# A change to a kernel

A Trainium2 kernel in raw Bass. Each change is traced through the code before it is run; then its result is given, and at the end why.

## The inputs

From the reference program:

~~~python
D_MODEL = 1024
BATCH = 1
SEQ = 256
DEPTH = 1
CHUNK = 64
N_META = 16
N_HEADS = 8
HEAD_DIM = 64
V_HEAD_DIM = 2 * HEAD_DIM
ATT_QK = N_HEADS * 2 * HEAD_DIM
ATT_V = N_HEADS * V_HEAD_DIM
CONV_CH = D_MODEL
CONV_K = 31
D_FF = 2816
FFN_CONV_K = 3
QB = 128
NEG_INF = -1e30
IN_COLS = 2 * ATT_QK + ATT_V + 2 * CONV_CH + 2 * D_MODEL
N_MEM = 256
EPS = 1e-6
NEG = -1e30
A_HEADS = 16
A_HEAD_DIM = 64
A_WIDTH = A_HEADS * A_HEAD_DIM
MOBA_BLOCK = 256
MOBA_TOPK = 3
MOBA_Q_CHUNK = 32
ROPE_THETA = 10000.0
B_HEADS = 8
B_KEY_DIM = 128
B_VAL_DIM = D_MODEL // B_HEADS
B_KEY_WIDTH = B_HEADS * B_KEY_DIM
B_VAL_WIDTH = B_HEADS * B_VAL_DIM
HGRN_CHUNK = 64
X_HEADS = 4
X_HEAD_DIM = D_MODEL // X_HEADS
FFN_HIDDEN = ((8 * D_MODEL + 3 * 256 - 1) // (3 * 256)) * 256
IN_WIDTHS = (A_WIDTH, A_WIDTH, A_WIDTH, B_KEY_WIDTH, B_KEY_WIDTH, B_VAL_WIDTH, B_VAL_WIDTH, D_MODEL, D_MODEL)
IN_WIDTH = A_WIDTH * 3 + B_KEY_WIDTH * 2 + B_VAL_WIDTH * 2 + D_MODEL * 2
def setup_inputs(seed=0):
    out = dict(first_inputs(seed))
    for name, value in second_inputs(seed + 1).items():
        if name != "x":
            out[name + "_2"] = value
    return out
def setup_inputs(seed=0):
    import zlib
    import numpy as np
    out = dict(_drawn_inputs(seed))
    spreads = {}
    factors = {'lambda_k1': 3.355,
     'lambda_q2': 3.542,
     'conv_dw_b': 3.691,
     'conv_ln_b': 6.857,
     'ffn_dw_b': 3.499,
     'norm_mix_g_2': 5.071,
     'hgrn_lb_logits_2': 3.103,
     'hgrn_norm_g_2': 8.0,
     'norm_x_g_2': 8.0,
     'norm_mem_g_2': 8.0,
     'norm_ffn_g_2': 16.42,
     'final_norm_g_2': 7.768}
    for name, (base, spread) in spreads.items():
        noise = np.random.default_rng([zlib.crc32(name.encode()), seed]).standard_normal(out[name].shape)
        drawn = base * np.exp(spread * noise) if base else spread * noise
        out[name] = __import__('jax').numpy.asarray(drawn.astype(out[name].dtype))
    for name, factor in factors.items():
        out[name] = (out[name] * factor).astype(out[name].dtype)
    return out
~~~

## The kernel

This version passes the check below. Parts that the changes do not touch are left out, as marked.

~~~python
from contextlib import ExitStack
import concourse.bass as bass
from concourse import mybir
F32 = mybir.dt.float32
F32R = mybir.dt.float32r
I32 = mybir.dt.int32
ALU = mybir.AluOpType
ACT = mybir.ActivationFunctionType
AX = mybir.AxisListType.X
P = 128
D = 1024
KB = D // P
# ... lines 13 to 17 left out
TQ = T1 - Q0
# ... lines 19 to 25 left out
LAMBDA_INIT = 0.8 - 0.6
MAGIC = 1.5 * 2.0 ** 23
TWO_PI = (6.28125, 0.0019350051879882812, 3.0199159819e-07)
PI_IN = 3.1415925
LEVELS = (64, 32, 16, 8, 4, 2, 1)
RING = 8
KEY_SCALE = 0.5 * P ** -0.5
# ... lines 33 to 40 stand in the diff
    ("norm_mix_g_2", KB), ("lb_logits", 2 * KB), ("hgrn_norm_g_2", KB), ("norm_x_g_2", KB), ("norm_mem_g_2", KB),
    ("norm_ffn_g_2", KB), ("final_norm_g_2", KB), ("lambdas", 4 * HD), ("ones", P), ("ident", P), ("rotate", P),
    ("inv_freq", 1), ("eps6", 1), ("eps5", 1), ("causal", P), ("level_masks", len(LEVELS) * P),
]
WIDTH = dict(TABLE)
AT = {}
TABLE_W = 0
# ... lines 48 to 50 left out
PHASES = [
    ("heads1", 4, (0, 1, 2, 3, 0, 1, 2, 3), (2,) * 8),
    ("mem_v", 1, (0, 1, 2, 3), (2,) * 4),
# ... lines 54 to 71 left out
SPLIT = ("heads1", "mem_v", "up1", "up1_end", "down1", "down1_end", "forget", "heads2", "mix_out2", "cross_q", "up2", "up2_end", "down2", "down2_end")
# ... lines 73 to 76 left out
BANKS = {"heads1": (0, 1, 2) * 5 + (1,), "mem_v": (0, 1, 2, 0, 1, 2, 0, 1), "heads2": (0, 1) * 8}
CONV_BANK = 3
DOWN_BANK = 4
class Stream:
# ... lines 81 to 108 left out
    def done(self, phase, i, t):
        _, done, _, _, _, _, tiles, _ = self.at[phase]
        return i * sum(tiles) + (done + t + 1)
    def bank(self, phase, t):
        return self.at[phase][7][t]
    def before(self, phase, i, t):
        _, _, _, used, _, _, _, banks = self.at[phase]
# ... lines 116 to 122 stand in the diff
BODY = {}
BODY[('tensor', 'heads1')] = {'kv_ready': 1, 'bank_read4': 4, 'probs_ready': 4, 'bank_read6': 4, 'bank_read7': 4}
BODY[('tensor', 'heads2')] = {'bank_read7': 4, 'khs_ready': 2, 'level_ready': 16, 'bank_read2': 2, 'bank_read3': 4, 'bank_read4': 4, 'probs_ready': 4, 'bank_read5': 4, 'bank_read6': 2}
BODY[('scalar', 'heads1')] = {'bank_full4': 4, 'max_ready': 4, 'probs_ready': 4, 'bank_full6': 4, 'bank_full7': 4}
BODY[('scalar', 'up1')] = {'act_ready0': 2, 'tap0': 8, 'gate_act': 4, 'act_ready1': 2}
BODY[('scalar', 'up2')] = {'gate_act': 4}
BODY[('scalar', 'heads2')] = {'bank_full7': 4, 'diff_ready': 14, 'level_ready': 16, 'bank_full4': 4, 'max_ready': 8, 'bank_full3': 4, 'bank_full5': 4, 'bank_full6': 4}
BODY[('vector', 'heads1')] = {'bank_full4': 4, 'dve_step': 79, 'bank_read4': 4, 'bank_full6': 4, 'conv_ready': 2}
BODY[('vector', 'up1')] = {'tap0': 8, 'dve_step': 8, 'gate_act': 4}
# ... lines 132 to 137 stand in the diff
class Tally:
    def __init__(self, engine):
        self.engine, self.base, self.inside, self.i, self.body = engine, {}, {}, None, {}
    def before(self, sem, k=1):
        v = self.now(sem)
        (self.base if self.i is None else self.inside)[sem.name] = \
            (self.base if self.i is None else self.inside).get(sem.name, 0 if self.i is not None else credit(sem.name)) + k
        return v
    def next(self, sem, k=1):
        self.before(sem, k)
        return self.now(sem)
    def now(self, sem, but=0):
        v = self.base.get(sem.name, credit(sem.name)) - but
        if self.i is not None:
            v = self.i * self.body.get(sem.name, 0) + (v + self.inside.get(sem.name, 0))
        return v
    def enter(self, loop, i):
        self.i, self.loop, self.inside = i, loop, {}
        self.body = BODY.get((self.engine, loop), {})
    def leave(self, iters):
        check_body(self.engine, self.loop, self.inside, self.body)
        for name, k in self.inside.items():
            self.base[name] = self.base.get(name, credit(name)) + iters * k
        self.i = None
def check_body(engine, loop, found, stated):
    assert found == stated, (engine, loop, found)
def hold(eng, sem, value):
    if not (isinstance(value, int) and value <= 0):
        eng.wait_ge(sem, value)
def blocks_kernel(nc, a):
    ctx = ExitStack()
    with ctx:
# ... lines 170 to 175 left out
        def sem(name):
            return ctx.enter_context(nc.semaphore(name))
# ... lines 178 to 181 left out
        xT = sb("xT", [P, KB, T1])
        sq = sb("sq", [P, KB, T1])
# ... lines 184 to 186 left out
        conv = sb("conv", [P, KB, TQ])
        branch = sb("branch", [P, 3 * KB, TQ])
# ... lines 189 to 192 left out
        rinv = sb("rinv", [P, T1])
        small = sb("small", [P, 96])
        parts = rounded("parts", [P, RING - HIGH, KB * CW], "ring", HIGH * KB * CW)
        x_high = rounded("x_high", [P, KB, T1], "xT")
        x_low = rounded("x_low", [P, KB, TQ], "glu")
        act_high = rounded("act_high", [P, FT, SEQ], "act")
        act_low = rounded("act_low", [P, FT, TQ], "branch")
# ... lines 200 to 205 left out
        ps = ctx.enter_context(nc.psum_tensor("ps", [P, 8, 512], F32))
# ... lines 207 to 219 left out
        ones, ident = col("ones", 0, P), col("ident", 0, P)
# ... lines 221 to 240 left out
        mem = carve(actf, 0, KB, SEQ)
        att_root = carve(actf, 2048, 2, 4 * TQ)
        vM = carve(actf, 4608, D)
        bT = conv_f = conv[:, :, :].rearrange("p a b -> p (a b)")
# ... lines 245 to 247 left out
        attf = branch[:, :, :].rearrange("p a b -> p (a b)")[:, 2 * KB * TQ:3 * KB * TQ]
# ... lines 249 to 252 left out
        sqf = sq[:, :, :].rearrange("p a b -> p (a b)")
# ... lines 254 to 288 left out
        table_in, res_in, mem_in, pos_in, out_sent = (sem(n) for n in ("table_in", "res_in", "mem_in", "pos_in", "out_sent"))
        landed = [sem(f"chunk_landed{s}") for s in range(RING)]
        tile_done = sem("tile_done")
        tile_read = [sem(f"tile_read{b}") for b in range(4)]
        bank_full = {b: sem(f"bank_full{b}") for b in range(2, 8)}
        bank_read = {b: sem(f"bank_read{b}") for b in range(2, 8)}
        dve_step, act_step, pool_step = sem("dve_step"), sem("act_step"), sem("pool_step")
        consts_ready = sem("consts_ready")
        squared, rooted, normed = sem("squared"), sem("rooted"), sem("normed")
        added, summed = sem("added"), sem("summed")
# ... lines 299 to 305 stand in the diff
        mixed = sem("mixed")
        tap0, gate_act = sem("tap0"), sem("gate_act")
        act_ready = [sem("act_ready0"), sem("act_ready1")]
        forget_ready, log_ready, cum_ready, lb_exp = sem("forget_ready"), sem("log_ready"), sem("cum_ready"), sem("lb_exp")
        angle_ready, rope_ready = sem("angle_ready"), sem("rope_ready")
        diff_ready, decay_ready, level_ready, khs_ready = (sem(n) for n in ("diff_ready", "decay_ready", "level_ready", "khs_ready"))
        hgrn_ready, tanh_ready = sem("hgrn_ready"), sem("tanh_ready")
        split_high, split_low = sem("split_high"), [sem("split_low0"), sem("split_low1")]
        x_high_ready, x_low_ready, hidden_high, hidden_low = (sem(n) for n in ("x_high_ready", "x_low_ready", "hidden_high", "hidden_low"))
        place_waited, diff_waited = sem("place_waited"), sem("diff_waited")
# ... lines 316 to 322 left out
            slot, p = STREAM.at[phase][5][c % len(STREAM.at[phase][5])], STREAM.parity(phase, c)
            cols = slice(half * HALF_CHUNK, (half + 1) * HALF_CHUNK)
            eng.wait_ge(split_high, STREAM.split(phase, i, c) * 2 - half)
            eng.tensor_tensor(parts[:, LOW - HIGH + p, cols], ring[:, slot, cols], parts[:, p, cols].bitcast(F32), ALU.subtract)\
               .then_inc(split_low[half], 1)
        block = ctx.enter_context(nc.Block())
        @block.sync
# ... lines 330 to 336 stand in the diff
                first, _, _, _, _, slots, _, _ = STREAM.at[phase]
                for sem_, value in free:
                    sp.wait_ge(sem_, value)
                sp.dma_start(ring[:, slots[c], :], a["weights"][i * len(slots) + (first + c)]).then_inc(landed[slots[c]], 16)
            def used(phase, i, c):
                if phase in SPLIT:
                    return [(split_low[0], STREAM.split(phase, i, c)), (split_low[1], STREAM.split(phase, i, c))]
# ... lines 344 to 346 left out
            for phase, iters, slots, tiles in PHASES:
                for c in range(len(slots)):
                    load(phase, 0, c, last[slots[c]])
                    if phase == "heads1" and c == 3:
                        sp.dma_start(mem[:, :, :], a["mem"]).then_inc(mem_in, 16)
                    last[slots[c]] = used(phase, 0, c)
                if iters > 1:
                    with sp.Fori(1, iters) as i:
# ... lines 355 to 370 left out
            sp.dma_start(a["out"], xT[:, :, 0:SEQ]).then_inc(out_sent, 16)
            sp.wait_ge(out_sent, 16)
        @block.tensor
        def _(pe):
            n = Tally("tensor")
            def tile(phase, i, t, moving, width, ready=None):
                b, c, e = STREAM.bank(phase, t), t // 2, t % 2
                slot = STREAM.at[phase][5][c]
                hold(pe, tile_read[b], STREAM.before(phase, i, t))
# ... lines 380 to 387 left out
            def by_token(phase, i, t, first, src, extra=None):
                b, c = STREAM.bank(phase, t), t // 2
                slot = STREAM.at[phase][5][c]
                hold(pe, tile_read[b], STREAM.before(phase, i, t))
# ... lines 392 to 401 left out
            def channel_sum(bank, src, width, ready, order=tuple(range(KB))):
                hold(pe, bank_read[bank], n.now(bank_read[bank]))
                for k in order:
                    pe.wait_ge(ready, n.next(ready))
                    mm = pe.matmul(ps[:, bank, 0:width], ones, src[:, k, 0:width], start=k == order[0], stop=k == order[-1])
                mm.then_inc(bank_full[bank], 1)
            def norm_sum_of_two(width, which, src=sq, bank=4):
                hold(pe, rooted, n.before(rooted))
                hold(pe, bank_read[bank], n.now(bank_read[bank]))
                pe.wait_ge(summed, SUMS[which])
                pe.matmul(ps[:, bank, 0:width], ones, src[:, 0, 0:width], start=True, stop=False)
                pe.wait_ge(squared, n.next(squared, KB))
# ... lines 414 to 513 left out
            def turn1(u):
                pe.wait_ge(probs_ready, n.next(probs_ready))
# ... lines 516 to 520 left out
            def values1(u):
                h = u // 2
                hold(pe, bank_read[6], n.now(bank_read[6]))
# ... lines 524 to 529 left out
            def heads1(i, start=False):
                def proj(t):
                    if t in (0, 1, 10, 11, 12, 13):
                        split_tile("heads1", i, t, x_high, x_low1, TQ, Q0)
                    elif t in (4, 5):
                        split_by_token("heads1", i, t, META + P * (t % 2), x_high, x_low1, extra=t == 5)
                    elif t < 10:
                        split_tile("heads1", i, t, x_high, x_low1, T1)
                    else:
                        pe.wait_ge(x_low_ready, 2 * KB)
                        split_tile("heads1", i, t, mem_high, mem_low, SEQ)
                if start:
                    split_chunk("heads1", 0, 0, TQ, first=0, x_low=x_low1, first_token=Q0)
                for t in range(2 * start, 5):
                    proj(t)
                if start:
                    norm_sum_of_two(SEQ, "mem", k_mem, 7)
# ... lines 547 to 563 left out
            heads1(0, True)
            with pe.Fori(0, 3) as i:
                n.enter("heads1", i)
                heads1(i + 1)
                n.leave(3)
            for j in range(2 * HEADS):
                m, h = j // HEADS, j % HEADS
                if j == 0:
                    hold(pe, bank_read[4], n.now(bank_read[4]))
# ... lines 573 to 575 left out
            def mem_v(t):
                split_by_token("mem_v", 0, t, P * (t % 2), mem_high, mem_low)
            mem_v(0)
            mem_v(1)
            mem_v(2)
            mem_v(3)
            pe.wait_ge(meta_probs, 1)
            hold(pe, bank_read[6], n.now(bank_read[6]))
# ... lines 584 to 586 left out
            mem_v(4)
            pe.wait_ge(meta_T, 1)
            hold(pe, bank_read[7], n.before(bank_read[7]))
            for h in range(HEADS):
                mm = pe.matmul(ps[:, 7, LEAD * h:LEAD * h + LEAD], vM[0:META, h * P:h * P + P], aMT[0:META, h, :],
                               start=True, stop=True)
            mm.then_inc(bank_full[7], 1)
            def head_sums(src, width, ready, first=None):
                for b in range(4, 8):
# ... lines 596 to 611 stand in the diff
            for t in range(8):
                tile("mix_out1", 0, t, lambda k: xT[:, k, 0:TQ], TQ, ready=(mixed, 1))
            norm_sum_of_two(TQ, "ffn1")
            def ffn(up, down, width, count):
                if up == "up1":
                    split_chunk(up, 0, 0, width, first=INPUTS["ffn1"] * KB)
                else:
                    split_raw(up, "ffn2", x_high, x_low, width)
                for c in range(1, 4):
                    split_chunk(up, 0, c, width)
                with pe.Fori(1, 5) as i:
# ... lines 623 to 650 left out
            ffn("up1", "down1", TQ, 1)
            hold(pe, rooted, n.before(rooted, 2))
            for k in range(KB):
                pe.wait_ge(squared, n.next(squared))
                mm = pe.matmul(ps[:, 4, 0:SEQ], both_weight[:, k, :], sq[:, k, 0:SEQ], start=k == 0, stop=k == KB - 1)
            mm.then_inc(bank_full[4], 1)
            for k in range(KB):
                mm = pe.matmul(ps[:, 5, 0:SEQ], ones, sq[:, k, 0:SEQ], start=k == 0, stop=k == KB - 1)
# ... lines 659 to 662 left out
            def rotate(i, src, t):
                hold(pe, bank_read[2], n.before(bank_read[2]))
                for b in range(2):
                    pe.wait_ge(tile_read[b], STREAM.before("heads2", i, t + b) + 1)
                pe.matmul(ps[:, 2, :], col("rotate", 0, P), src[:, :, :].rearrange("p a b -> p (a b)"),
                          start=True, stop=True).then_inc(bank_full[2], 1)
            def scores2(j):
                s, half = j // 2, j % 2
                rows = slice(HD * half, HD * half + HD)
                if j == 0:
                    hold(pe, bank_read[2], n.now(bank_read[2]))
# ... lines 674 to 677 left out
            def turn2(j):
                pe.wait_ge(probs_ready, n.next(probs_ready))
# ... lines 680 to 699 left out
            def hgrn_scores(h, g):
                if g == 0:
                    hold(pe, bank_read[7], n.before(bank_read[7]))
                    pe.wait_ge(khs_ready, n.next(khs_ready))
                    pe.wait_ge(level_ready, n.next(level_ready, 2))
# ... lines 705 to 709 left out
                elif g == 1:
                    hold(pe, bank_read[3], n.before(bank_read[3]))
                    pe.wait_ge(level_ready, n.next(level_ready, 4))
# ... lines 713 to 715 left out
                else:
                    hold(pe, bank_read[7], n.before(bank_read[7]))
                    pe.wait_ge(level_ready, n.next(level_ready, 2))
# ... lines 719 to 784 left out
            def scores_x(h):
# ... lines 786 to 788 left out
                pe.wait_ge(tile_read[b], STREAM.before("cross_q", 0, t) + 1)
# ... lines 790 to 794 left out
            def turn_x(h):
                pe.wait_ge(probs_ready, n.next(probs_ready))
# ... lines 797 to 832 left out
        def _(sc):
# ... lines 834 to 839 left out
            def copy_tile(phase, i, t, out, src, scale=1.0, fn=ACT.Copy):
                b = STREAM.bank(phase, t)
                sc.wait_ge(tile_done, STREAM.done(phase, i, t))
                sc.activation(out, src, fn, scale=scale).then_inc(tile_read[b], 1)
# ... lines 844 to 889 left out
            def heads1(i, start=False):
                def ahead1(c):
                    high_parts("heads1", i, c + 2, STREAM.done("heads1", i, 2 * c + 1))
                def tanh1(t, out):
                    bk = STREAM.bank("heads1", t)
                    sc.wait_ge(tile_done, STREAM.done("heads1", i, t))
                    sc.activation(out, ps[:, bk, 0:out.shape[-1]], ACT.Tanh, scale=0.5).then_inc(tile_read[bk], 1)
                hold(sc, bank_full[4], n.before(bank_full[4], 4))
                for t in (0, 1):
                    copy_tile("heads1", i, t, qT[:, t, :], ps[:, STREAM.bank("heads1", t), 0:TQ], HD ** -0.5)
                ahead1(0)
                if start:
                    sc.wait_ge(mem_in, 16)
                    for k in range(KB):
                        act_fn(k_mem[:, k, :], mem[:, k, :], ACT.Square, squared)
                for t in (2, 3):
                    copy_tile("heads1", i, t, kT[:, t - 2, :], ps[:, STREAM.bank("heads1", t), 0:T1])
                ahead1(1)
                hold(sc, bank_full[7], n.now(bank_full[7]))
                copy_tile("heads1", i, 4, vN[:, 0, :], ps[:, STREAM.bank("heads1", 4), 0:CW])
                for t in range(4):
                    sc.wait_ge(tile_read[STREAM.bank("heads1", t)], STREAM.before("heads1", i, t) + 1)
                sc.activation(qM[:, bass.ds(i * 2, 2), :], qT[:, :, 0:LEAD], ACT.Copy)
                sc.activation(kM[:, bass.ds(i * 2, 2), :], kT[:, :, 0:META], ACT.Copy)
                if start:
# ... lines 915 to 917 left out
                    x_high_parts(mem_high, k_mem, SEQ, NORMS["mem"] * KB, range(4))
                sc.wait_ge(tile_done, STREAM.done("heads1", i, 5))
                bk = STREAM.bank("heads1", 5)
                sc.activation(vM[0:META, bass.ds(i * CW, CW)], ps[0:META, bk, CW:2 * CW], ACT.Copy)
                sc.activation(v_meta[0:META, :], ps[0:META, bk, CW:2 * CW], ACT.Copy).then_inc(kv_ready, 1)
                sc.activation(vN[:, 1, :], ps[:, bk, 0:CW], ACT.Copy).then_inc(tile_read[bk], 1)
                ahead1(2)
                exps1(0)
                if start:
                    x_high_parts(mem_high, k_mem, SEQ, NORMS["mem"] * KB, range(4, KB))
                hold(sc, tile_read[STREAM.bank("heads1", 9)], STREAM.before("heads1", i, 6))
# ... lines 929 to 948 left out
                copy_tile("heads1", i, 14, k_mem[:, i * 2, :], ps[:, STREAM.bank("heads1", 14), 0:SEQ])
                output1(i, 3)
                copy_tile("heads1", i, 15, k_mem[:, i * 2 + 1, :], ps[:, STREAM.bank("heads1", 15), 0:SEQ])
                ahead1(7)
            heads1(0, True)
            with sc.Fori(0, 3) as i:
                n.enter("heads1", i)
                heads1(i + 1)
                n.leave(3)
# ... lines 958 to 961 left out
            def mem_v(t):
                copy_tile("mem_v", 0, t, v_mem[:, t % 2, t // 2 * CW:(t // 2 + 1) * CW],
                          ps[:, STREAM.bank("mem_v", t), 0:CW])
                if t in (1, 3):
                    high_parts("mem_v", 0, t // 2 + 2, STREAM.done("mem_v", 0, t))
            mem_v(0)
            mem_v(1)
            mem_v(2)
            mem_v(3)
            sc.wait_ge(bank_full[6], n.next(bank_full[6]))
            sc.activation(aMT[0:META, :, :], ps[0:META, 6, 0:LEAD * HEADS].rearrange("p (h q) -> p h q", q=LEAD),
                          ACT.Copy).then_inc(meta_T, 1)
            mem_v(4)
            sc.wait_ge(bank_full[7], n.next(bank_full[7]))
            sc.activation(att[:, :, 0:LEAD], ps[:, 7, 0:LEAD * HEADS].rearrange("p (h q) -> p h q", q=LEAD),
                          ACT.Copy).then_inc(bank_read[7], 1)
# ... lines 978 to 985 stand in the diff
                sc.wait_ge(centered, k + 1)
# ... lines 987 to 996 stand in the diff
                sc.wait_ge(conv_scaled, k + 1)
                sc.activation(conv[:, k, :], conv[:, k, :], ACT.Silu, scale=col("conv_ln_w", k),
                              bias=col("conv_ln_b", k)).then_inc(conv_act, 1)
            def down_high(down, between=None):
                free = [STREAM.done(down, d // 4, d % 4) for d in range(8)] + [STREAM.done(down + "_end", 0, 0)]
                for d in range(9):
# ... lines 1003 to 1008 left out
            def squares_of_sum(phase, src, then=None, raw=None, weight=None):
                load_table(ACT.Sqrt)
                for t in range(KB + 1):
# ... lines 1012 to 1014 left out
                    if t < KB:
                        b = STREAM.bank(phase, t)
                        sc.wait_ge(tile_read[b], STREAM.before(phase, 0, t) + 1)
                        act_fn(sq[:, t, 0:src(t).shape[-1]], src(t), ACT.Square, squared)
# ... lines 1019 to 1028 left out
            root_of_mean(4, TQ, D, "eps6", root[:, 0:TQ], rooted)
            x_high_parts(x_high, sq, TQ, NORMS["ffn1"] * KB)
# ... lines 1031 to 1036 left out
            def ffn_taps(up, weights):
                def group(phase, i, j, g):
                    hold(sc, act_ready[g % 2], n.before(act_ready[g % 2], 2))
                    for e in range(4):
# ... lines 1041 to 1047 left out
                        if e == 1:
                            for x in range(2):
                                tx = 4 * (g % 2) * (phase == up) + x
                                sc.wait_ge(tile_read[STREAM.bank(phase, tx)], STREAM.before(phase, i, tx) + 1)
# ... lines 1052 to 1056 left out
            with sc.Fori(0, 5) as i:
                n.enter("up1", i)
# ... lines 1059 to 1061 left out
                n.leave(5)
            group("up1_end", 0, 20, 0)
            def squares_after_down(down, src):
                load_table(ACT.Sqrt)
                for t in range(KB):
                    sc.wait_ge(tile_read[t // 2], STREAM.before(down + "_end", 0, t // 2) + 1)
                    act_fn(sq[:, t, 0:SEQ], src(t), ACT.Square, squared)
            def weights_of_both():
                sc.wait_ge(hidden_low, FT)
                for k in range(KB):
                    sc.activation(both_weight[:, k, :], ones, ACT.Copy, scale=both_col[:, k:k + 1])
# ... lines 1073 to 1098 left out
            def decay(x):
                sc.wait_ge(diff_ready, n.next(diff_ready))
                reuse(x)
                sc.activation(el[:, x % 2, :], dl[:, x % 2, :], ACT.Exp).then_inc(decay_ready, 1)
            def cross_decay(i, h):
# ... lines 1104 to 1106 left out
                sc.activation(cross_e[:, 1, :], bh[:, P:SEQ], ACT.Exp).then_inc(decay_ready, 1)
# ... lines 1108 to 1119 left out
            def output2(i, s):
                sc.wait_ge(bank_full[6], n.now(bank_full[6]))
# ... lines 1122 to 1202 left out
            for t in range(KB):
# ... lines 1204 to 1206 left out
                sc.activation(x_high[:, t, 0:SEQ], sq[:, t, 0:SEQ], ACT.Copy).then_inc(x_high_ready, 1)
# ... lines 1208 to 1242 left out
            def gates2(phase, i, g):
                for x in range(2):
                    t = 4 * (g % 2) * (phase == "up2") + x
                    b = STREAM.bank(phase, t)
                    sc.wait_ge(tile_read[b], STREAM.before(phase, i, t) + 1)
# ... lines 1248 to 1260 left out
        def _(ve):
# ... lines 1262 to 1271 left out
            def add_squares(which, src, width):
                for k in range(1, KB - 1):
                    ve.wait_ge(squared, SQUARES[which] * KB + k + 1)
                    ins = ve.tensor_tensor(src[:, 0, 0:width], src[:, 0, 0:width], src[:, k, 0:width], ALU.add)
                    if k < KB - 2:
                        step(ins)
                    else:
                        ins.then_inc(summed, 1)
            def x_low_parts(dst, src, high, width, name):
                for k in range(KB):
                    ve.wait_ge(x_high_ready, INPUTS[name] * KB + k + 1)
                    ve.tensor_tensor(dst[:, k, 0:width], src[:, k, 0:width], high[:, k, 0:width].bitcast(F32), ALU.subtract)\
                      .then_inc(x_low_ready, 1)
# ... lines 1285 to 1307 left out
            def combine1(u):
# ... lines 1309 to 1314 left out
                ve.scalar_tensor_tensor(a1[:, 0:width], ps[:, 5, 0:width], coef[:, 0:1], a1[:, 0:width],
                                        ALU.mult, ALU.add).then_inc(probs_ready, 1)
            def glu1(i, h):
                b, g = STREAM.bank("heads1", 8 + h), STREAM.bank("heads1", 6 + h)
                ve.wait_ge(tile_read[g], STREAM.before("heads1", i, 6 + h) + 1)
                ve.wait_ge(tile_done, STREAM.done("heads1", i, 8 + h))
                ve.scalar_tensor_tensor(glu[:, i * 2 + h, TAPS - 1:TAPS - 1 + T1], tanh_b[:, h, :], 1.0,
                                        ps[:, b, 0:T1], ALU.add, ALU.mult).then_inc(tile_read[b], 1)
            def pair(j):
                return slice(j, j + 2) if isinstance(j, int) else bass.ds(j, 2)
            def conv_lead(j):
# ... lines 1326 to 1331 left out
                step(ve.tensor_tensor(conv[:, pair(j), 0:LEAD], lead_s, spread(bias, LEAD), ALU.add))
            def conv_taps(j, first, end):
                for k in range(first, end):
                    for h in range(2):
                        w = col("conv_dw_w", (j + h) * TAPS + k)
                        u = glu[:, j + h, META + k:META + k + SEQ]
                        acc = ps[:, CONV_BANK, h * SEQ:(h + 1) * SEQ]
                        if k == 0:
                            hold(ve, conv_ready, n.now(conv_ready))
                            ve.tensor_scalar(acc, u, w, col("conv_dw_b", j + h), ALU.mult, ALU.add)\
                              .then_inc(dve_step, 1)
                            n.before(dve_step)
                        elif k < TAPS - 1:
                            ve.wait_ge(dve_step, n.now(dve_step, 1))
                            ve.scalar_tensor_tensor(acc, u, w, acc, ALU.mult, ALU.add).then_inc(dve_step, 1)
                            n.before(dve_step)
                        else:
                            ve.wait_ge(dve_step, n.now(dve_step, 1 - h))
                            ve.scalar_tensor_tensor(conv[:, j + h, LEAD:TQ], u, w, acc, ALU.mult, ALU.add)\
                              .then_inc(conv_ready, 1)
                if end == TAPS:
                    n.before(conv_ready, 2)
            def pair1(i, earlier):
# ... lines 1355 to 1360 left out
                if earlier is None:
                    x_low_parts(mem_low, k_mem, mem_high, SEQ, "mem")
# ... lines 1363 to 1371 left out
                ve.wait_ge(tile_read[STREAM.bank("heads1", 9)], STREAM.before("heads1", i, 9) + 1)
# ... lines 1373 to 1381 left out
            with ve.Fori(0, 3) as i:
                n.enter("heads1", i)
                pair1(i + 1, i * 2)
                n.leave(3)
# ... lines 1386 to 1395 left out
            step(ve.reciprocal(m_sum, m_sum))
            step(ve.tensor_tensor(sM[0:LEAD, :, :], sM[0:LEAD, :, :], spread(m_sum, META), ALU.mult))
            ve.scalar_tensor_tensor(aM[0:LEAD, :, :], sM[0:LEAD, HEADS:, :], neg_lam[0:LEAD, :], sM[0:LEAD, 0:HEADS, :],
                                    ALU.mult, ALU.add).then_inc(meta_probs, 1)
            conv_taps(6, 18, TAPS)
            n.next(bank_full[4], 2)
            ve.wait_ge(bank_full[CONV_BANK], n.next(bank_full[CONV_BANK]))
# ... lines 1403 to 1408 stand in the diff
                step(ve.reciprocal(r_g, r_g))
                step(ve.scalar_tensor_tensor(heads, heads, sub_w, r_g, ALU.mult, ALU.mult))
                ve.scalar_tensor_tensor(heads, gates[:, 4 * g:4 * g + 4, :].rearrange("p h t -> p (h t)"), 1.0, heads,
                                        ALU.add, ALU.mult).then_inc(att_gated, 1)
            n.next(bank_full[CONV_BANK])
            ve.wait_ge(bank_read[CONV_BANK], n.next(bank_read[CONV_BANK]))
            step(ve.reciprocal(rinv[:, 0:TQ], root[:, 0:TQ]))
            for k in range(KB):
                ve.tensor_tensor(conv[:, k, :], conv[:, k, :], rinv[:, 0:TQ], ALU.mult).then_inc(conv_scaled, 1)
            ve.wait_ge(bank_read[7], 1 + 4 * 4 + 1 + 1)
            gate_heads(0)
            for t in range(KB):
# ... lines 1421 to 1426 left out
                ve.scalar_tensor_tensor(xT[:, t, 0:TQ], gates[:, KB + t, :], 1.0, ps[:, b, 0:TQ], ALU.add, ALU.mult)\
                  .then_inc(tile_read[b], 1)
                ve.wait_ge(tile_read[b], STREAM.before("conv_out", 0, t) + 1)
                ve.tensor_tensor(xT[:, t, 0:TQ], xT[:, t, 0:TQ], att[:, t, :], ALU.add).then_inc(mixed, 1)
            def add_tiles(phase, dst, width, then=None, raw=None, low=None, weight=None, which=None):
                def low_raw(t):
                    ve.wait_ge(x_high_ready, INPUTS[which] * KB + t + 1)
                    ve.scalar_tensor_tensor(low[:, t, 0:SEQ], dst(t), col(weight, t), raw[:, t, 0:SEQ].bitcast(F32),
                                            ALU.mult, ALU.subtract).then_inc(x_low_ready, 1)
                for t in range(KB + 1):
# ... lines 1437 to 1441 left out
                    if t < KB:
                        b = STREAM.bank(phase, t)
                        ve.wait_ge(tile_done, STREAM.done(phase, 0, t))
                        ve.scalar_tensor_tensor(dst(t), ps[:, b, 0:width], HALF[phase], dst(t), ALU.mult, ALU.add)\
                          .then_inc(tile_read[b], 1)
                    if raw is not None and 0 < t < KB:
                        low_raw(t - 1)
            def inverse_root(width, roots):
                ve.wait_ge(rooted, roots)
                step(ve.reciprocal(rinv[:, 0:width], root[:, 0:width]))
# ... lines 1452 to 1461 left out
            def tables1():
# ... lines 1463 to 1466 left out
                step(ve.tensor_scalar(turns, ang, 0.15915494309189535, MAGIC, ALU.mult, ALU.add))
                step(ve.tensor_scalar(turns, turns, -MAGIC, None, ALU.add))
                for part in TWO_PI:
                    step(ve.scalar_tensor_tensor(ang, turns, -part, ang, ALU.mult, ALU.add))
                ve.tensor_scalar(sin, ang, -PI_IN, PI_IN, ALU.max, ALU.min).then_inc(angle_ready, 1)
                step(ve.tensor_scalar(ang, ang, 1.5707963267948966, None, ALU.add))
                step(ve.tensor_scalar(over, ang, 3.141592653589793, -6.283185307179586, ALU.is_gt, ALU.mult))
                step(ve.tensor_tensor(ang, ang, over, ALU.add))
# ... lines 1475 to 1480 left out
                step(ve.tensor_tensor(lb_t[:, 16:24], lb_t[:, 0:8], lb_t[:, 8:16], ALU.add))
                step(ve.reciprocal(lb_t[:, 16:24], lb_t[:, 16:24]))
                step(ve.tensor_tensor(lb, lb_t[:, 0:8], lb_t[:, 16:24], ALU.mult))
                step(ve.tensor_scalar(one_lb, lb, -1.0, 1.0, ALU.mult, ALU.add))
# ... lines 1485 to 1499 left out
            def group1(phase, i, j, g):
                for e in range(4):
# ... lines 1502 to 1510 left out
                    ve.scalar_tensor_tensor(acc, ps[:, b, 2:SEQ + 2], tap(2), acc, ALU.mult, ALU.add)\
                      .then_inc(tile_read[b], 1)
                    if e >= 2:
                        ve.wait_ge(tile_read[b], STREAM.before(phase, i, t) + 1)
                        ve.wait_ge(gate_act, n.next(gate_act))
                        ve.tensor_tensor(branch[:, j + (e - 2), 0:SEQ], silu_g[:, 2 * (g % 2) + e - 2, :], acc, ALU.mult)\
                          .then_inc(act_ready[g % 2], 1)
# ... lines 1518 to 1525 left out
            def add_down(down, dst):
                for b in range(4):
                    ve.wait_ge(tile_done, STREAM.done(down + "_end", 0, 2 + b))
                    ve.tensor_tensor(dst(b), ps[:, DOWN_BANK + b, :].rearrange("p (t s) -> p t s", s=SEQ), dst(b), ALU.add)\
                      .then_inc(tile_read[b], 1)
# ... lines 1531 to 1539 left out
            for t in range(KB):
                b = STREAM.bank("forget", t)
                ve.wait_ge(tile_read[b], STREAM.before("forget", 0, t) + 1)
# ... lines 1543 to 1558 left out
            def level(i, h, x):
                l, m = x % 7, LEVELS[x % 7]
                ve.wait_ge(decay_ready, n.next(decay_ready))
# ... lines 1562 to 1564 left out
                ve.tensor_tensor(ql[:, l, :].rearrange("p (b m) -> p b m", m=m), halves(qh[:, h, :], m)[:, :, 1, :],
                                 e[:, :, 1, :], ALU.mult).then_inc(level_ready, 1)
            def cross_level(i, h):
                ve.wait_ge(decay_ready, n.next(decay_ready))
                ve.tensor_tensor(kx, kh[:, i * 2 + h, 0:P], cross_e[:, 0, :], ALU.mult)
                ve.tensor_tensor(qx, qh[:, h, P:SEQ], cross_e[:, 1, :], ALU.mult).then_inc(level_ready, 1)
# ... lines 1571 to 1595 left out
            def rope2(x, bank):
# ... lines 1597 to 1600 left out
                ve.tensor_tensor(x, x, rope_t, ALU.add).then_inc(bank_read[bank], 1)
# ... lines 1602 to 1608 left out
            def normalise2():
# ... lines 1610 to 1612 left out
                ve.tensor_scalar(p2[:, P:3 * P], p2[:, P:3 * P], rden[:, 1:2], None, ALU.mult).then_inc(probs_ready, 1)
            def silu2(i, t, x, tanh, out):
                b = STREAM.bank("heads2", t)
                ve.wait_ge(tanh_ready, n.next(tanh_ready))
                ve.scalar_tensor_tensor(out, tanh, 1.0, ps[:, b, 0:SEQ], ALU.add, ALU.mult).then_inc(tile_read[b], 1)
# ... lines 1618 to 1623 left out
            with ve.Fori(0, 4) as i:
# ... lines 1625 to 1628 left out
                ve.wait_ge(tile_read[1], STREAM.before("heads2", i, 1) + 1)
# ... lines 1630 to 1670 left out
            def gate_a(ts):
                for t in ts:
                    b = STREAM.bank("branch_a", t)
                    ve.wait_ge(tile_done, STREAM.done("branch_a", 0, t))
                    ve.scalar_tensor_tensor(xT[:, t, 0:SEQ], gates[:, t, 0:SEQ], 1.0, ps[:, b, 0:SEQ], ALU.add, ALU.mult)\
                      .then_inc(tile_read[b], 1)
# ... lines 1677 to 1687 left out
            def low_mixed(t):
                ve.wait_ge(x_high_ready, INPUTS["mixed2"] * KB + t + 1)
                ve.tensor_tensor(x_low[:, t, 0:SEQ], sq[:, t, 0:SEQ], x_high[:, t, 0:SEQ].bitcast(F32), ALU.subtract)\
                  .then_inc(x_low_ready, 1)
            for t in range(KB):
                b = STREAM.bank("branch_b", t)
                ve.wait_ge(tile_done, STREAM.done("branch_b", 0, t))
                ve.scalar_tensor_tensor(branch_t[:, t % 2, :], gates[:, KB + t, 0:SEQ], 1.0, ps[:, b, 0:SEQ], ALU.add, ALU.mult)\
                  .then_inc(tile_read[b], 1)
                ve.wait_ge(tile_read[b], STREAM.before("branch_b", 0, t) + 1)
                ve.tensor_tensor(sq[:, t, 0:SEQ], xT[:, t, 0:SEQ], branch_t[:, t % 2, :], ALU.add).then_inc(mixed, 1)
# ... lines 1699 to 1707 left out
            def query_x(h):
                for t in (2 * h, 2 * h + 1):
                    b = STREAM.bank("cross_q", t)
                    ve.wait_ge(tile_done, STREAM.done("cross_q", 0, t))
                    ve.scalar_tensor_tensor(qX[:, t, :], ps[:, b, 0:SEQ], SEQ ** -0.5, rinv[:, 0:SEQ], ALU.mult, ALU.mult)\
                      .then_inc(tile_read[b], 1)
# ... lines 1714 to 1716 left out
            for h in range(4):
# ... lines 1718 to 1725 left out
                ve.tensor_scalar(pX[:, 1, :], pX[:, 1, :], rden[:, 1:2], None, ALU.mult).then_inc(probs_ready, 1)
# ... lines 1727 to 1730 left out
            def group2(phase, i, j, g):
                for x in range(2):
# ... lines 1733 to 1735 left out
                    ve.tensor_tensor(taps[:, 2 * (g % 2) + x, :], ps[:, b, 0:SEQ], rinv[:, 0:SEQ], ALU.mult)\
                      .then_inc(tile_read[b], 1)
                behind(phase, i, 2 * (g % 2) * (phase == "up2"), "up2")
                for x in range(2):
# ... lines 1740 to 1742 left out
                    step(ve.tensor_tensor(ps[:, b, 0:SEQ], ps[:, b, 0:SEQ], rinv[:, 0:SEQ], ALU.mult))
                    ve.wait_ge(gate_act, n.next(gate_act))
                    ve.tensor_tensor(branch[:, j + x, 0:SEQ], silu_g[:, 2 * (g % 2) + x, :], ps[:, b, 0:SEQ], ALU.mult)\
                      .then_inc(tile_read[b], 1)
                behind(phase, i, 2 * (g % 2) * (phase == "up2") + 1, "up2")
            with ve.Fori(0, 5) as i:
                n.enter("up2", i)
                group2("up2", i, i * 4, 0)
                group2("up2", i, i * 4 + 2, 1)
                n.leave(5)
# ... lines 1753 to 1755 left out
            norm(SEQ, lambda k: res2[:, k, :], lambda k: xT[:, k, 0:SEQ], "final_norm_g_2", 8)
        @block.gpsimd
        def _(gp):
            n = Tally("gpsimd")
            def low_g(phase, i, c):
                low_half(gp, phase, i, c, 0)
            def add_squares(which, first, end, width):
                for k in range(first, end):
                    gp.wait_ge(squared, SQUARES[which] * KB + k + 1)
                    if k > 1:
                        gp.wait_ge(added, n.now(added))
                    ins = gp.tensor_tensor(sq[:, 0, 0:width], sq[:, 0, 0:width], sq[:, k, 0:width], ALU.add)
                    if k < KB - 2:
                        ins.then_inc(added, 1)
                        n.before(added)
                    else:
                        ins.then_inc(summed, 1)
            def hidden_parts(j):
                for x in range(2):
                    gp.tensor_copy(act_high[:, j + x, :], branch[:, j + x, 0:SEQ]).then_inc(hidden_high, 1)
                for x in range(2):
                    gp.wait_ge(hidden_high, n.next(hidden_high))
                    gp.sem_inc(diff_waited, 1)
                    gp.tensor_tensor(act_low[:, j + x, 0:SEQ], branch[:, j + x, 0:SEQ], act_high[:, j + x, :].bitcast(F32), ALU.subtract)\
                      .then_inc(hidden_low, 1)
            def ffn_parts(up, down, made, width):
                add_squares("ffn" + up[-1], 1, 5, width)
                low_g(up, 0, 0)
                add_squares("ffn" + up[-1], 5, 7, width)
                low_g(up, 0, 1)
                with gp.Fori(0, 5) as i:
                    n.enter(up, i)
# ... lines 1788 to 1792 left out
                    n.leave(5)
# ... lines 1794 to 1800 left out
                for d in range(3):
                    low_g(down + "_end", 0, d)
            def made1(phase, i, g):
                gp.wait_ge(act_ready[g], n.next(act_ready[g], 2))
            def made2(phase, i, g):
                for t in (4 * g + 2, 4 * g + 3):
                    gp.wait_ge(tile_read[STREAM.bank(phase, t)], STREAM.before(phase, i, t) + 1)
# ... lines 1808 to 1818 stand in the diff
            low_g("forget", 0, 0)
            low_g("forget", 0, 1)
            gp.wait_ge(final_ready, 1)
            for k in range(KB):
                gp.wait_ge(final_scaled, k + 1)
                gp.tensor_tensor(res2[:, k, :], res2[:, k, :], final_root, ALU.mult).then_inc(final_done, 1)
                if k in (3, 7):
# ... lines 1826 to 1828 left out
            gp.wait_ge(cum_ready, HEADS)
            gp.memset(kl, 0.0).then_inc(pool_step, 1)
            gp.wait_ge(pool_step, n.next(pool_step))
            with gp.Fori(0, 4) as i:
                n.enter("heads2", i)
                for x in (0, 1, "low 2", 2, 3, "low 3", 4, 5, "low 4", 6, "low 5", 7, 8, "low 6", 9, 10, 11, 12, 13,
# ... lines 1835 to 1842 left out
                    hold(gp, decay_ready, n.now(decay_ready) - (x != 0))
                    n.before(decay_ready, 1 + (x % 7 == 6))
                    gp.sem_inc(diff_waited, 1)
                    gp.tensor_tensor(d[:, :, 0, :], middle, b[:, :, 0, :], ALU.subtract)
                    gp.tensor_tensor(d[:, :, 1, :], b[:, :, 1, :], middle, ALU.subtract).then_inc(diff_ready, 1)
                n.leave(4)
            low_g("mix_out2", 0, 0)
            low_g("mix_out2", 0, 1)
            add_squares("cross", 1, 2, SEQ)
            low_g("mix_out2", 0, 2)
            add_squares("cross", 2, 4, SEQ)
            low_g("mix_out2", 0, 3)
            add_squares("cross", 4, 7, SEQ)
# ... lines 1856 to 1935 left out
~~~

## The check

Each version is built for the chip and then run in the instruction-level simulator with its race detector on. The run must end, and the outputs must be finite and agree with the reference within bounds. A version can fail by a data race, a semaphore race, a deadlock, NaN or inf, wrong values, a read of memory that it has not written, or a refusal by the build. The simulator fills memory that was never written with NaN and refuses most reads of bytes that still belong to an earlier tile.

## Change 1, to the kernel above

~~~diff
--- before.py
+++ after.py
@@ -33,8 +33,8 @@
 LOG_MIN = 2.0 ** -63
 NORMS = {"mix1": 0, "mem": 1, "ffn1": 2, "mix2": 3, "out": 4}
 CW = 2 * P
-SQUARES = {"mix1": 0, "mem": 1, "ffn1": 4, "cross": 7, "ffn2": 8}
-SUMS = {"mix1": 1, "mem": 2, "ffn1": 3, "cross": 4, "ffn2": 5}
+SQUARES = {"mix1": 0, "mem": 1, "conv": 3, "ffn1": 4, "cross": 7, "ffn2": 8}
+SUMS = {"mix1": 1, "mem": 2, "conv": 3, "ffn1": 4, "cross": 5, "ffn2": 6}
 TABLE = [
     ("norm_mix_w", KB), ("subln_w", 1), ("conv_dw_w", KB * TAPS), ("conv_dw_b", KB), ("conv_ln_w", KB),
     ("conv_ln_b", KB), ("norm_ffn_w", KB), ("ffn_dw_w", 2 * FT * 3), ("ffn_dw_b", 2 * FT), ("norm_final_w", KB),
@@ -116,7 +116,7 @@
         b = banks[t]
         return i * banks.count(b) + (1 + used[b] + banks[:t].count(b))
 STREAM = Stream()
-CREDITED = ("tile_read", "bank_full", "bank_read", "probs_ready", "level_ready", "decay_ready", "conv_ready", "act_ready")
+CREDITED = ("tile_read", "bank_full", "bank_read", "probs_ready", "level_ready", "decay_ready", "conv_ready", "conv_added", "act_ready")
 INPUTS = {"mix1": 0, "mem": 1, "ffn1": 2, "mix2": 3, "mixed2": 4, "cross": 5, "ffn2": 6}
 def credit(name):
     return 1 if name.startswith(CREDITED) else 0
@@ -132,6 +132,7 @@
 BODY[('vector', 'cumulate')] = {}
 BODY[('vector', 'heads2')] = {'tanh_ready': 4, 'decay_ready': 16, 'bank_full2': 2, 'dve_step': 24, 'bank_full7': 4, 'bank_read7': 4, 'bank_full3': 4, 'bank_read3': 2, 'bank_full4': 4, 'bank_read4': 4}
 BODY[('vector', 'up2')] = {'gate_act': 4, 'dve_step': 4}
+BODY[('gpsimd', 'heads1')] = {'conv_added': 2}
 BODY[('gpsimd', 'up1')] = {'act_ready0': 2, 'hidden_high': 4, 'act_ready1': 2}
 BODY[('gpsimd', 'heads2')] = {'decay_ready': 16}
 BODY[('gpsimd', 'up2')] = {'hidden_high': 4}
@@ -299,7 +300,7 @@
         final_scaled, final_ready, final_done = sem("final_scaled"), sem("final_ready"), sem("final_done")
         max_ready, probs_ready = sem("max_ready"), sem("probs_ready")
         kv_ready = sem("kv_ready")
-        conv_ready = sem("conv_ready")
+        conv_ready, conv_added = sem("conv_ready"), sem("conv_added")
         meta_shift, meta_exp, meta_probs, meta_T, meta_done = (sem(n) for n in ("meta_shift", "meta_exp", "meta_probs", "meta_T", "meta_done"))
         att_gated = sem("att_gated")
         centered, conv_root, conv_scaled, conv_act = (sem(n) for n in ("centered", "conv_root", "conv_scaled", "conv_act"))
@@ -330,7 +331,7 @@
         def _(sp):
             for k in range(0, KB, 2):
                 sp.dma_start(res[:, k:k + 2, :], a["h_in"][:, k:k + 2, :]).then_inc(res_in, 16)
-            for s in [*tile_read, *bank_full.values(), *bank_read.values(), probs_ready, level_ready, decay_ready, conv_ready, *act_ready]:
+            for s in [*tile_read, *bank_full.values(), *bank_read.values(), probs_ready, level_ready, decay_ready, conv_ready, conv_added, *act_ready]:
                 sp.sem_inc(s, 1)
             last = [[] for _ in range(RING)]
             def load(phase, i, c, free):
@@ -596,16 +597,25 @@
                     hold(pe, bank_read[b], n.before(bank_read[b]))
                     pe.wait_ge(ready, n.next(ready) if first is None else first + b - 3)
                     pe.matmul(ps[:, b, 0:width], ones, src(b - 4), start=True, stop=True).then_inc(bank_full[b], 1)
+            hold(pe, bank_read[CONV_BANK], n.now(bank_read[CONV_BANK]))
             pe.wait_ge(conv_ready, 1 + KB)
-            channel_sum(CONV_BANK, conv, TQ, conv_ready)
-            mem_v(5)
+            pe.wait_ge(conv_added, 1 + KB - 2)
+            pe.matmul(ps[:, CONV_BANK, 0:TQ], ones, rinv[:, 0:TQ], start=True, stop=False)
+            pe.matmul(ps[:, CONV_BANK, 0:TQ], ones, conv[:, KB - 2, :], start=False, stop=False)
+            pe.matmul(ps[:, CONV_BANK, 0:TQ], ones, conv[:, KB - 1, :], start=False, stop=True)\
+              .then_inc(bank_full[CONV_BANK], 1)
             att_first = n.before(squared, HEADS)
             head_sums(lambda j: sq[:, j, 0:TQ], TQ, squared, att_first)
+            mem_v(5)
             pe.wait_ge(centered, KB)
-            channel_sum(CONV_BANK, xT, TQ, squared)
+            pe.wait_ge(summed, SUMS["conv"])
+            pe.matmul(ps[:, CONV_BANK, 0:TQ], ones, xT[:, 0, 0:TQ], start=True, stop=False)
+            pe.wait_ge(squared, n.next(squared, KB))
+            pe.matmul(ps[:, CONV_BANK, 0:TQ], ones, xT[:, KB - 1, 0:TQ], start=False, stop=True)\
+              .then_inc(bank_full[CONV_BANK], 1)
             n.before(bank_read[CONV_BANK])
+            head_sums(lambda j: sq[:, 4 + j, 0:TQ], TQ, squared, att_first + 4)
             mem_v(6)
-            head_sums(lambda j: sq[:, 4 + j, 0:TQ], TQ, squared, att_first + 4)
             mem_v(7)
             for t in range(8):
                 tile("conv_out", 0, t, lambda k: conv[:, k, :], TQ, ready=(conv_act, 1))
@@ -978,8 +988,6 @@
             sc.wait_ge(bank_read[7], 1 + 4 * 4 + 1)
             for h in range(HEADS):
                 act_fn(sq[:, h, 0:TQ], att[:, h, :], ACT.Square, squared)
-                if h == 3:
-                    mem_v(5)
             n.next(bank_full[4])
             n.next(bank_full[CONV_BANK])
             for k in range(KB):
@@ -987,10 +995,11 @@
                 act_fn(xT[:, k, 0:TQ], conv[:, k, :], ACT.Square, squared)
             for j in range(4):
                 root_of_mean(4 + j, TQ, P, "eps6", att_root[:, 0, j * TQ:(j + 1) * TQ], bank_read[4 + j])
+            mem_v(5)
             root_of_mean(CONV_BANK, TQ, D, "eps5", root[:, 0:TQ], bank_read[CONV_BANK])
-            mem_v(6)
             for j in range(4):
                 root_of_mean(4 + j, TQ, P, "eps6", att_root[:, 1, j * TQ:(j + 1) * TQ], bank_read[4 + j])
+            mem_v(6)
             for k in range(KB):
                 if k == 4:
                     mem_v(7)
@@ -1403,6 +1412,7 @@
             for k in range(KB):
                 ve.scalar_tensor_tensor(conv[:, k, :], ps[:, CONV_BANK, 0:TQ], -1.0 / D, conv[:, k, :], ALU.mult, ALU.add)\
                   .then_inc(centered, 1)
+            add_squares("conv", xT, TQ)
             def gate_heads(g):
                 heads = att[:, 4 * g:4 * g + 4, :].rearrange("p h t -> p (h t)")
                 r_g = att_root[:, g, :]
@@ -1808,11 +1818,25 @@
             def both(phase, i, c):
                 low_half(gp, phase, i, c, 1)
                 low_half(gp, phase, i, c, 0)
-            with gp.Fori(0, 4) as i:
+            def add_conv(j):
+                for x in range(2):
+                    gp.wait_ge(conv_added, n.now(conv_added))
+                    gp.tensor_tensor(rinv[:, 0:TQ], rinv[:, 0:TQ], conv[:, j + x, :], ALU.add).then_inc(conv_added, 1)
+                    n.before(conv_added)
+            gp.memset(rinv[:, 0:TQ], 0.0).then_inc(pool_step, 1)
+            gp.wait_ge(pool_step, n.next(pool_step))
+            for c in range(8):
+                if c == 1:
+                    gp.wait_ge(x_low_ready, KB)
+                both("heads1", 0, c)
+            with gp.Fori(0, 3) as i:
+                n.enter("heads1", i)
                 for c in range(8):
-                    if c == 1:
-                        gp.wait_ge(x_low_ready, KB)
-                    both("heads1", i, c)
+                    both("heads1", i + 1, c)
+                    if c == 4:
+                        gp.wait_ge(conv_ready, i * 2 + (1 + 2))
+                        add_conv(i * 2)
+                n.leave(3)
             for c in range(4):
                 both("mem_v", 0, c)
             ffn_parts("up1", "down1", made1, TQ)
~~~

### Trace

1. Hunks in order.
- `SQUARES`/`SUMS`: adds "conv" at 3 and 3, and moves "ffn1", "cross" and "ffn2" to sums 4, 5 and 6.
- `CREDITED`, the semaphore declaration and the sync engine's credit list: new semaphore `conv_added`, starting at 1.
- `BODY[('gpsimd','heads1')]`: states 2 increments of `conv_added` per trip.
- PE: the first channel sum on `CONV_BANK` (3) becomes three matmuls over `rinv`, `conv[:,6]`, `conv[:,7]`. The second becomes two over `xT[:,0]`, `xT[:,7]`. `mem_v(5)` moves after the first `head_sums`, and the second `head_sums` moves before `mem_v(6)`.
- Scalar: `mem_v(5)` and `mem_v(6)` move later.
- Vector: `add_squares("conv", xT, TQ)` after centering.
- GpSimd: a memset of `rinv[:, 0:TQ]`, `heads1` trip 0 peeled, a three-trip loop, and `add_conv` after chunk 4 of each.

2. Do the squares counts fit? `squared` gets 8 from mix1, 8 from mem, 8 from `att` and 8 from the conv squares. The conv range is therefore 25 to 32, and `SQUARES["conv"] * KB` = 24. With k=1 vector waits for 26; with k=6 it waits for 31. ffn1 starts at 32 = 4*8. PE takes 8 through `att_first = n.before(squared, HEADS)`, and `n.next(squared, KB)` then gives 32, so `xT[:,7]` is written. The count closes.

3. Does `summed` stay aligned? mix1 gives 1, mem 2, conv 3, ffn1 4, cross 5, ffn2 6. PE waits for `SUMS["conv"]` = 3, and the later waits read the same table. `add_squares` sums k=1..6 into `xT[:,0]`, and PE adds 0 and 7. All eight are covered once.

4. Does `conv_added` count? It starts at 1 by the sync engine. In trip i, `n.now(conv_added)` is 2i+1 and then 2i+2. Trip 0 waits 1, 2; trip 1 waits 3, 4; trip 2 waits 5, 6. The end value is 7. PE waits for `1 + KB - 2` = 7. `n.leave(3)` finds 2 inside, as stated in `BODY`. Each add waits on the previous add's semaphore, so the read-modify-write of `rinv` is ordered among the adds.

5. Is `conv` ready for each add? `conv_ready` has credit 1 and rises by 2 per pair. GpSimd waits `i * 2 + (1 + 2)`: 3, 5, 7 for pairs 0, 2, 4. The pair covered by trip i is `conv[:, 2i]` and `conv[:, 2i+1]`. PE takes 6 and 7 under `conv_ready` 9. This closes.

6. Can the wait after chunk 4 block? Vector's `pair1(i + 1, i * 2)` finishes that pair during the same trip. Chunks 5 to 7 are split by GpSimd only after the wait. If the last taps stand behind a combine that needs PE work queued after tiles 10 to 13, there would be a cycle. Vector's lines 1373 to 1381 and PE's 547 to 563 are left out, so this stays open and carries little weight.

7. Does the PE/scalar reorder deadlock? PE: `head_sums` 1, `mem_v(5)`, conv squares, `head_sums` 2, `mem_v(6)`, `mem_v(7)`. Scalar: `att` squares, conv squares, four roots, `mem_v(5)`, conv root, four roots, `mem_v(6)`, then `mem_v(7)` at k=4. The order matches. `mem_v` banks are 0,1,2,0,1,2,0,1: tile 5 needs tile 2's read, 6 needs 3's and 7 needs 4's, all earlier on scalar. The second `head_sums` needs `bank_read[4..7]` from the first four roots, which scalar issues first. Vector's `add_squares` needs only scalar's squares, which precede the roots. No cycle appears.

8. Is bank 3 safe? The dropped second hold on `bank_read[CONV_BANK]` is covered by `pe.wait_ge(centered, KB)`: vector has read the mean by then. The first matmul has `start=True`, the last `stop=True`, and nothing else accumulates in bank 3 between. The Trainium skill's PSUM page requires the first matmul of a group to clear the bits, and that holds.

9. Who else touches `rinv`, and is the memset ordered against them? On GpSimd, everything printed before the memset is a definition: `low_g`, `add_squares`, `hidden_parts`, `ffn_parts`, `made1`, `made2`, `both`, `add_conv`. The omitted lines 1788 to 1800 lie inside `ffn_parts`. So `gp.memset(rinv[:, 0:TQ], 0.0)` is GpSimd's first instruction, with no wait before it. It runs at the very start.

10. Is `rinv` idle from then until `add_conv`? It is declared `[P, T1]`, wider than the TQ and SEQ uses printed, and the width T1 belongs to mix1's input (`xT` is `[P, KB, T1]`). Vector's norms read a root and write a reciprocal into `rinv`, as `inverse_root` prints: `ve.reciprocal(rinv[:, 0:width], root[:, 0:width])`. The mix1 and mem norms run at the start of vector's stream, in omitted lines (1285 to 1307). Their own `rinv` lines are not printed, but shape and helper point to `rinv` as their reciprocal buffer.

11. If so, what orders the memset against mix1's reciprocal? The memset only raises `pool_step`, which GpSimd itself waits on. Vector's printed path to mix1 goes through `squared`, `summed` and `rooted`, none of which GpSimd raises for mix1. The old wait `gp.wait_ge(x_low_ready, KB)`, which shows mix1's normalised values were consumed, comes only at `c == 1`, after the memset. So the two writes to `rinv` are unordered.

12. Would the value survive even without a race report? mem's norm happens inside trip 0, since PE issues `norm_sum_of_two(SEQ, "mem", k_mem, 7)` after `proj(4)`. Its reciprocal would land in `rinv` after the memset and before trip 1's `add_conv`. The partial sum would then start from mem's reciprocal roots instead of zero. Centering would be wrong by 128/1024 of that value, so both views of this placement fail.

13. Later uses: vector's `reciprocal(rinv[:, 0:TQ], ...)` for conv follows `bank_read[CONV_BANK]`, after PE's read of `rinv` has completed through `bank_full` and centering. This closes.

14. Counts, PSUM and queue order all hold. The weak place is the unguarded memset of a buffer that the early norms appear to use. It is met first, as an unordered write against vector's mix1 reciprocal; wrong conv means would follow, and a cycle at chunk 4 is a lesser possibility. The mix1 lines are unseen, so some chance of passing remains. The forecast is a data race on `rinv`.

Verdict before the run: it fails with a data race (chance of passing: 30 in 100).

### Result

The version passed the check. It also gave the right result on a Trainium2 chip.

## Why change 1 passed

A near version failed with a data race:

~~~text
PsumBankConflict: PSUM bank conflict (core 0): PE WRITE(ps) and the earlier DVE WRITE(ps) both use PSUM bank 3, partitions 0-31, and nothing orders them: the earlier instruction is DVE instruction #423 and engine PE is only synchronized with DVE instructions through #405.
[cut]
~~~

From that version to this one:

~~~diff
--- before.py
+++ after.py
@@ -117,5 +117,5 @@
         return i * banks.count(b) + (1 + used[b] + banks[:t].count(b))
 STREAM = Stream()
-CREDITED = ("tile_read", "bank_full", "bank_read", "probs_ready", "level_ready", "decay_ready", "conv_ready", "act_ready")
+CREDITED = ("tile_read", "bank_full", "bank_read", "probs_ready", "level_ready", "decay_ready", "conv_ready", "conv_added", "act_ready")
 INPUTS = {"mix1": 0, "mem": 1, "ffn1": 2, "mix2": 3, "mixed2": 4, "cross": 5, "ffn2": 6}
 def credit(name):
@@ -332,5 +332,5 @@
             for k in range(0, KB, 2):
                 sp.dma_start(res[:, k:k + 2, :], a["h_in"][:, k:k + 2, :]).then_inc(res_in, 16)
-            for s in [*tile_read, *bank_full.values(), *bank_read.values(), probs_ready, level_ready, decay_ready, conv_ready, *act_ready]:
+            for s in [*tile_read, *bank_full.values(), *bank_read.values(), probs_ready, level_ready, decay_ready, conv_ready, conv_added, *act_ready]:
                 sp.sem_inc(s, 1)
             last = [[] for _ in range(RING)]
@@ -599,7 +599,7 @@
                     pe.matmul(ps[:, b, 0:width], ones, src(b - 4), start=True, stop=True).then_inc(bank_full[b], 1)
             hold(pe, bank_read[CONV_BANK], n.now(bank_read[CONV_BANK]))
-            pe.wait_ge(conv_added, KB - 2)
+            pe.wait_ge(conv_ready, 1 + KB)
+            pe.wait_ge(conv_added, 1 + KB - 2)
             pe.matmul(ps[:, CONV_BANK, 0:TQ], ones, rinv[:, 0:TQ], start=True, stop=False)
-            pe.wait_ge(conv_ready, 1 + KB)
             pe.matmul(ps[:, CONV_BANK, 0:TQ], ones, conv[:, KB - 2, :], start=False, stop=False)
             pe.matmul(ps[:, CONV_BANK, 0:TQ], ones, conv[:, KB - 1, :], start=False, stop=True)\
~~~

The weakest place is PSUM bank 3. Vector keeps its running convolution there, `acc = ps[:, CONV_BANK, h * SEQ:(h + 1) * SEQ]`, and PE's new sum starts in the same bank. Operand readiness is not enough: `rinv` holds only pairs 0, 2 and 4, while pair 6 can still be writing the bank after `rinv` is complete.

The line that holds is `pe.wait_ge(conv_ready, 1 + KB)` placed before the first matmul. `conv_ready` starts at 1 and each pair adds 2, so 9 means that all four pairs are done. Its last increments sit on the final taps, which read `acc` and write `conv`, after `dve_step` waits on the earlier taps that wrote the bank.

Apart from the hold on `bank_read[CONV_BANK]`, which both versions have, the near version waited only for `conv_added` before the `rinv` matmul and put the `conv_ready` wait after it. The credit lines in the diff only move the count: 6 from zero and 7 from one both mean six adds. The message names a PE write and an earlier DVE write in bank 3, with PE synchronized only through #405 while the write is #423. That write is likely a tap of pair 6.

The rule is in the message and on the skill's PSUM page: two engines must be ordered per bank and quadrant. The old kernel had the same wait before `channel_sum`.

The memset of `rinv` raced with nothing in the run.

The trace in hindsight. Step 10 failed: "shape and helper point to `rinv` as their reciprocal buffer" was assumed, not shown. `inverse_root` is defined in vector's stream after the conv_out loop, so the earlier mix1 and mem code could not call it. Every printed access to `rinv` on vector comes after `conv_ready` is complete. Steps 11, 12 and 14 then rested on an access that no printed line makes.

Step 8 asked whether bank 3 is safe but examined only the second sum, through `centered`. For the first sum it named no line that orders PE against vector's taps. Step 5 read `conv_ready` 9 only as readiness of `conv[:,6]` and `conv[:,7]`. The definition of `acc` in `conv_taps` shows that this wait also guards the bank.

The second suspicion, step 6's cycle at chunk 4, is absent from the passing version: the run ended. The counts in steps 2 to 4 hold.

To carry over. When a PSUM accumulation is started early on a partial sum, check that its first matmul waits for the last access by another engine to that bank, not only for its own operands. Before blaming a helper for an early access, check where in the engine's stream it is defined.
